# A change to a kernel

A Trainium2 kernel in raw Bass. Each change is traced through the code before it is run; then its result is given, and at the end why.

## The inputs

From the reference program:

~~~python
D_MODEL = 2048
BATCH = 1
SEQ = 256
DEPTH = 1
DEC_BATCH = 8
DEC_SEQ = 4
PAST_LEN = 256
PAGE_SIZE = 128
N_HEADS = 16
HEAD_DIM = 64
D_ATTN = N_HEADS * HEAD_DIM
D_CONV = 1024
CONV_W = 3
D_FF = ((8 * D_MODEL // 3 + 255) // 256) * 256
Q_BLOCK = 128
RMS_EPS = 1e-6
ATTN_SCALE = HEAD_DIM ** -0.5
FORGET_BIAS_INIT = 4.0
IN_SIZES = (D_ATTN, D_ATTN, D_ATTN, N_HEADS, D_CONV, D_CONV, D_CONV, D_MODEL, D_MODEL)
N_IN = sum(IN_SIZES)
kernel_name = "fox_shortconv_gated_hybrid_step"
_drawn_inputs = setup_inputs
def setup_inputs(seed: int = 0) -> dict:
    key = jax.random.key(seed)
    ks = jax.random.split(key, 24)
    n_pages = PAST_LEN // PAGE_SIZE
    n_pool = (DEC_BATCH * n_pages * 5) // 4
    nrm = lambda k, shape, s=1.0: jax.random.normal(k, shape, jnp.float32) * s
    page_table = jax.random.permutation(ks[0], n_pool)[:DEC_BATCH * n_pages]
    page_table = page_table.reshape(DEC_BATCH, n_pages).astype(jnp.int32)
    return {
        "x_prompt": nrm(ks[1], (BATCH, SEQ, D_MODEL)),
        "x_sample": nrm(ks[2], (DEC_BATCH, DEC_SEQ, D_MODEL)),
        "cache_k": nrm(ks[3], (DEPTH, n_pool, PAGE_SIZE, N_HEADS, HEAD_DIM)),
        "cache_v": nrm(ks[4], (DEPTH, n_pool, PAGE_SIZE, N_HEADS, HEAD_DIM)),
        "cache_logf": jax.nn.log_sigmoid(FORGET_BIAS_INIT + nrm(ks[5], (DEPTH, n_pool, PAGE_SIZE, N_HEADS), 0.5)),
        "state_conv": nrm(ks[6], (DEPTH, DEC_BATCH, CONV_W - 1, D_CONV)),
        "page_table": page_table,
        "c_prompt": nrm(ks[7], (BATCH, D_MODEL)),
        "c_sample": nrm(ks[8], (DEC_BATCH, D_MODEL)),
        "w_ada": nrm(ks[9], (DEPTH, D_MODEL, 6 * D_MODEL), 0.5 * D_MODEL ** -0.5),
        "b_ada": nrm(ks[10], (DEPTH, 6 * D_MODEL), 0.02),
        "g_pre1": 1.0 + nrm(ks[11], (DEPTH, D_MODEL), 0.02),
        "w_in": nrm(ks[12], (DEPTH, D_MODEL, N_IN), D_MODEL ** -0.5),
        "b_f": FORGET_BIAS_INIT + nrm(ks[13], (DEPTH, N_HEADS), 0.5),
        "w_conv": nrm(ks[14], (DEPTH, CONV_W, D_CONV), CONV_W ** -0.5),
        "w_oa": nrm(ks[15], (DEPTH, D_ATTN, D_MODEL), D_ATTN ** -0.5),
        "w_ob": nrm(ks[16], (DEPTH, D_CONV, D_MODEL), D_CONV ** -0.5),
        "w_o": nrm(ks[17], (DEPTH, D_MODEL, D_MODEL), D_MODEL ** -0.5),
        "g_post1": 1.0 + nrm(ks[18], (DEPTH, D_MODEL), 0.02),
        "g_pre2": 1.0 + nrm(ks[19], (DEPTH, D_MODEL), 0.02),
        "w_ffn_in": nrm(ks[20], (DEPTH, D_MODEL, 2 * D_FF), D_MODEL ** -0.5),
        "w_ffn_out": nrm(ks[21], (DEPTH, D_FF, D_MODEL), D_FF ** -0.5),
        "g_post2": 1.0 + nrm(ks[22], (DEPTH, D_MODEL), 0.02),
    }
def setup_inputs(seed=0):
    import zlib
    import numpy as np
    out = dict(_drawn_inputs(seed))
    spreads = {}
    factors = {'cache_logf': 8.0, 'g_post1': 8.0, 'g_pre2': 23.221, 'g_post2': 33.091}
    for name, (base, spread) in spreads.items():
        noise = np.random.default_rng([zlib.crc32(name.encode()), seed]).standard_normal(out[name].shape)
        drawn = base * np.exp(spread * noise) if base else spread * noise
        out[name] = __import__('jax').numpy.asarray(drawn.astype(out[name].dtype))
    for name, factor in factors.items():
        out[name] = (out[name] * factor).astype(out[name].dtype)
    return out
~~~

## The kernel

This version passes the check below. Parts that the changes do not touch are left out, as marked.

~~~python
from contextlib import ExitStack, contextmanager
import numpy as np
import concourse.bass as bass
import concourse.mybir as mybir
from concourse.alu_op_type import AluOpType as ALU
F32 = mybir.dt.float32
F32R = mybir.dt.float32r
I32 = mybir.dt.int32
ACT = mybir.ActivationFunctionType
AX = mybir.AxisListType
P = 128
EPS = 1e-6
# ... lines 13 to 17 left out
MT = SN // P
class Own:
    def __init__(self, eng, sem):
        self.eng, self.sem, self.n, self.turn = eng, sem, 0, 0
    def mark(self, ins):
        ins.then_inc(self.sem, 1)
        self.n += 1
# ... lines 25 to 27 left out
    def wait(self, n=None):
        self.eng.wait_ge(self.sem, (self.n if n is None else n) + self.turn)
    @contextmanager
    def loop(self, count, per):
        start = self.n
        with self.eng.Fori(0, count) as i:
            self.turn = i * per
            yield i
            assert self.n - start == per, (self.n - start, per)
        self.turn = 0
        self.n = start + per * count
def layer(nc, x_prompt, x_sample, cache_k, cache_v, cache_logf, state_conv, page_table, c_prompt,
# ... lines 40 to 42 left out
    _, TP, D = x_prompt.shape
    SB, ST, _ = x_sample.shape
    TS = SB * ST
    NT = TP + TS
    _, POOL, PAGE, H, DH = cache_k.shape
    NPG = page_table.shape[1]
    DA = H * DH
    DC = w_conv.shape[2]
# ... lines 51 to 54 left out
    KC = DC // P
# ... lines 56 to 60 left out
    assert PAGE == P and NPG == 2 and DH == 64 and TP == 2 * P and CW == 3 and KT == 16
    assert KA == 8 and KC == 8 and NT <= 512 and KF == 11 * SK and SB == 8 and ST == 4
# ... lines 63 to 65 left out
    CB, CC = CU + DC, CU + 2 * DC
    CGA = CU + 3 * DC
    CGB = CGA + D
    HALVES = DC // SN
# ... lines 70 to 87 left out
    assert N_UCB + ROUNDS == N_QKV
# ... lines 89 to 114 left out
    assert ADA_FIRST == 2 * SK + SPARE and F_ADA == 2 and (ADA_T - SPARE) * SN == 5 * D
# ... lines 116 to 129 left out
    CT = KA // 2
    ctx = ExitStack()
    with ctx:
        def sem(name):
            return ctx.enter_context(nc.semaphore(name))
        base = -(-nc.sbuf_base // 64) * 64
        at = [base]
        def place(name, shape, dt=F32, where=None):
            size = 4 * int(np.prod(shape[1:]))
            if where is None:
                where = at[0]
                at[0] += -(-size // 32) * 32
            assert where % 32 == 0, name
            return nc.alloc_sbuf_tensor_at(name, shape, dt, offset=where)
        ident = place("ident", [P, P])
        ones = place("ones", [P, TP])
        mask_q = place("mask_q", [P, TP])
        sqr = place("sqr", [P, NT])
        vecT = place("vecT", [P, 4 * KT + CW * KC])
        bT = place("bT", [P, NMOD * KT])
        mods = place("mods", [P, NMOD * KT, NC])
        modA = place("modA", [P, KT, NC])
        modG = place("modG", [P, KT, NC])
        cT = place("cT", [P, KT, 32])
        sel = place("sel", [H, KA, 2 * ST])
        sel4 = place("sel4", [ST, 4, ST])
        c4 = place("c4", [ST, ST])
        selq = place("selq", [32 + ST, CT, 32])
        cq = place("cq", [H, TS])
        lf = place("lf", [H, NT])
        lfr = place("lfr", [P, 3, H])
        bf = place("bf", [H, 1])
        small = place("small", [P, 16])
        table = place("table", [1, SB * NPG], I32)
        ada_sb = place("ada_sb", [P, SN])
        rstd = place("rstd", [P, NT])
        lfc = place("lfc", [P, SB, NPG, H], where=at[0] - -(-4 * NT // 32) * 32)
        raw = [place(f"raw{s}", [P, SK, SN]) for s in range(RAW)]
        off_split = at[0]
        w_hi, w_lo = zip(*[(place(f"w_hi{s}", [P, SK, SN], F32R), place(f"w_lo{s}", [P, SK, SN], F32R))
                           for s in range(SPLIT)])
        xT = place("xT", [P, KT, NT])
        off_act = at[0]
        a_hi = place("a_hi", [P, KT, NT], F32R)
        a_lo = place("a_lo", [P, KT, NT], F32R)
        R = at[0]
        top = nc.sbuf_usable_end
        assert R + RAW * SK * SN * 4 + 4 * KA * NT * 4 + 4672 <= top
        B_ACT8 = KA * NT * 4
        ada = [place(f"ada{s}", [P, SK, SN], where=R + s * SK * SN * 4) for s in range(RAW)]
        o_qkv = R + RAW * SK * SN * 4
        qT = place("qT", [P, KA, NT], where=o_qkv)
        kT = place("kT", [P, KA, NT], where=o_qkv + B_ACT8)
        vT = place("vT", [P, KA, NT], where=o_qkv + 2 * B_ACT8)
        yT = place("yT", [P, KC, NT], where=o_qkv + 3 * B_ACT8)
        tail = o_qkv + 4 * B_ACT8
        sq4 = place("sq4", [P, SK, NT], where=tail)
        x_rows = place("x_rows", [P, 3, D], where=off_split)
        c_rows = place("c_rows", [NC, D], where=off_split + 3 * D * 4)
        squares = place("squares", [P, D], where=off_act)
        diag = place("diag", [P, 3, P], where=off_act + D * 4 + 1024 + DC * 4)
        c_sig = place("c_sig", [P, KT, NC], where=off_act + D * 4 + 1024 + DC * 4 + 3 * P * 4)
        assert D * 4 + 1024 + DC * 4 + 3 * P * 4 + KT * NC * 4 <= KT * NT * 4
        vec_rows = place("vec_rows", [4 * KT + CW * KC, P], where=off_act + D * 4)
        b_rows = place("b_rows", [NMOD * KT, P], where=off_act + D * 4 + 512)
        st_rows = place("st_rows", [SB * 2, DC], where=off_act + D * 4 + 1024)
        xn = [place(f"xn{j}", [P, SK, NT], where=o_qkv + j * SK * NT * 4) for j in range(2)]
        o = o_qkv
        z_p = place("z_p", [P, KC, CW - 1 + TP], where=o); o += KC * (CW - 1 + TP) * 4
        z_s = place("z_s", [P, KC, SB, CW - 1 + ST], where=o); o += KC * SB * (CW - 1 + ST) * 4
        u_t = place("u_t", [P, MT, NT], where=o); o += MT * NT * 4
        conv = place("conv", [P, MT, NT], where=o); o += MT * NT * 4
        acc_C = place("acc_C", [P, MT, NT], where=o - MT * NT * 4)
        acc_B = place("acc_B", [P, MT, NT], where=tail)
        acc_u1 = place("acc_u1", [P, MT, NT], where=o_qkv + 3 * B_ACT8)
        acc_C1 = place("acc_C1", [P, MT, NT], where=o_qkv + 3 * B_ACT8 + MT * NT * 4)
        acc_B1 = place("acc_B1", [P, MT, NT], where=o); o += MT * NT * 4
        acc_half = (u_t, acc_C, acc_B, acc_u1, acc_C1, acc_B1)
        lfz = place("lfz", [H, NT], where=o); o += NT * 4
        lfe = place("lfe", [H, NT], where=o); o += NT * 4
# ... lines 210 to 218 stand in the diff
        upto = place("upto", [P, TP], where=R + 3 * DA * 4)
        after = place("after", [P, P], where=R + 3 * DA * 4 + TP * 4)
        suf = [place(f"suf{j}", [P, SB * NPG // 2, CT, 2, 4 * ST], where=x)
               for j, x in ((0, R + 3 * DA * 4 + (TP + P) * 4), (1, tail))]
        assert 3 * DA * 4 + (TP + P) * 4 + SB * NPG * P * 2 <= 2 * B_ACT8 and tail + SB * NPG * P * 2 <= top
        w = R + 2 * B_ACT8
        bias_s = place("bias_s", [P, SB, KEYS], where=w); w += SB * KEYS * 4
        q_bd = place("q_bd", [P, CT, 80], where=w); w += CT * 80 * 4
        ncum = place("ncum", [DH + H, 3 * P], F32R, where=w); w += 3 * P * 4
        pick = place("pick", [DH + H, H], F32R, where=w); w += H * 4
        newk = place("newk", [32 + ST, TS], where=w); w += TS * 4
        assert w <= o_qkv, (w, o_qkv)
        w = off_split
        KTs = [place(f"KTs{j}", [P, KA, KEYS], where=x) for j, x in ((0, w), (1, o_qkv + 2 * B_ACT8))]
        v_rows = [place("v_rows0", [P, 2, 512], where=w + KA * KEYS * 4)]
        assert KA * KEYS * 4 + 2 * 512 * 4 <= 2 * SK * SN * 4
        w = off_split + 2 * SK * SN * 4
        v_rows.append(place("v_rows1", [P, 2, 512], where=w)); w += 2 * 512 * 4
        v_new = place("v_new", [TS, DA], where=w); w += DA * 4
        pT_s = place("pT_s", [P, 3 * P], where=w); w += 3 * P * 4
        pT_p = [place(f"pT_p{j}", [P, 3 * P], where=w + j * 3 * P * 4) for j in range(2)]; w += 6 * P * 4
        s_s = place("s_s", [P, KEYS], where=w); w += KEYS * 4
        assert w <= off_split + 2 * SPLIT * SK * SN * 4, w - off_split
        w = tail
        s_p = [place(f"s_p{j}", [P, 3 * P], where=w + j * 3 * P * 4) for j in range(2)]; w += 6 * P * 4
        o_s = place("o_s", [P, 2 * P], where=w); w += 2 * P * 4
        assert w <= top
        y_hi = place("y_hi", [P, KC, NT], F32R, where=o_qkv)
        y_lo = place("y_lo", [P, KC, NT], F32R, where=o_qkv + B_ACT8)
        m_T = place("m_T", [P, KT, NT], where=o_qkv + 2 * B_ACT8)
        gate_a = place("gate_a", [P, MT, NT], where=R + 2 * B_ACT8)
        gate_b = place("gate_b", [P, MT, NT], where=R + 2 * B_ACT8 + MT * NT * 4)
        r_T = place("r_T", [P, KT, NT], where=R)
        sq4b = place("sq4b", [P, SK, NT], where=off_act + (KT - SK) * NT * 4)
        x1A = place("x1A", [P, KT, NT], where=off_act + KT * NT * 4)
        ada_o = [place(f"ada_o{s}", [P, SK, SN], where=R + KT * NT * 4 + s * SK * SN * 4) for s in range(RAW)]
        assert R + KT * NT * 4 + RAW * SK * SN * 4 <= o_qkv + 2 * B_ACT8
        ada_t = [place(f"ada_t{s}", [P, SK, SN], where=o_qkv + 2 * B_ACT8 + s * SK * SN * 4) for s in range(2)]
        ada_t += ada_o[2:4]
        assert o_qkv + 2 * B_ACT8 + 2 * SK * SN * 4 <= tail
        hid = place("hid", [P, KF, NT], where=R)
        f_T = place("f_T", [P, KT, NT], where=R + KF * NT * 4)
        assert KF * NT * 4 + KT * NT * 4 <= tail - R
        sg = place("sg", [P, MT, NT], where=tail)
        y_rows = place("y_rows", [P, 3, D], where=R)
        bank = [ctx.enter_context(nc.psum_tensor(f"bank{b}", [P, 512], F32)) for b in range(8)]
        s_c, s_rows, s_bf, s_x, s_wf, s_table, s_lfc = (sem(n) for n in (
            "c_in", "rows_in", "bf_in", "x_in", "wf_in", "table_in", "lfc_in"))
        raw_full = [sem(f"raw_full{s}") for s in range(RAW)]
        ada_full = [sem(f"ada_full{s}") for s in range(RAW)]
        ada_right = [sem(f"ada_right{s}") for s in range(RAW)]
        ada_t_full = [sem(f"ada_t_full{s}") for s in range(RAW)]
        s_out, s_kout = sem("out_done"), sem("kout_done")
        raw_turn, mm_turn, ada_turn, bank_turn = (sem(n) for n in (
            "raw_turn", "mm_turn", "ada_turn", "bank_turn"))
        hi_done = sem("hi_done")
        act_hi, act_lo = sem("act_hi"), sem("act_lo")
        consts, c_sigm, c_silu, cT_ps, cT_ready = (sem(n) for n in (
            "consts", "c_sigm", "c_silu", "cT_ps", "cT_ready"))
        rows_ps, vec_ready, x_ps = sem("rows_ps"), sem("vec_ready"), sem("x_ps")
        ada_copied, ada_T, ada_mods = (sem(n) for n in ("ada_copied", "ada_T", "ada_mods"))
        sq_done, sqr_done, ms_ps, ms_done, root_done, x1_done, x1A_done, f_done = (sem(n) for n in (
            "sq_done", "sqr_done", "ms_ps", "ms_done", "root_done", "x1_done", "x1A_done", "f_done"))
        rstd_ready, eps_done = sem("rstd_ready"), sem("eps_done")
        sumsq_done, diag_done, diag_ps = sem("sumsq_done"), sem("diag_done"), sem("diag_ps")
        x_upd, x_early, early_lo, x_act = sem("x_upd"), sem("x_early"), sem("early_lo"), sem("x_act")
        gate_done, m_done = sem("gate_done"), sem("m_done")
        f_ps, f_z, f_ln, f_lf, lfr_ps, lfr_done, cum_ps, cum_done = (sem(n) for n in (
            "f_ps", "f_z", "f_ln", "f_lf", "lfr_ps", "lfr_done", "cum_ps", "cum_done"))
        s_zout = sem("zout_done")
        fixed, newk_ready, pool_sel, sums_ready = (sem(n) for n in ("fixed", "newk_ready", "pool_sel", "sums_ready"))
        z_ready, z_ps, z_out = sem("z_ready"), sem("z_ps"), sem("z_out")
        y_made = sem("y_made")
        rowT_ps, rowT_a, rowT_d, suf_ps, suf_done, sufT_ps, sufT_done = (sem(n) for n in (
            "rowT_ps", "rowT_a", "rowT_d", "suf_ps", "suf_done", "sufT_ps", "sufT_done"))
        S_ps, S_max, S_exp, S_norm, PT_ps, PT_out, O_ps, O_hi, O_lo = (
            sem(n) for n in ("S_ps", "S_max", "S_exp", "S_norm", "PT_ps", "PT_out", "O_ps", "O_hi", "O_lo"))
        sK_ps, sK_a, sK_d, sK_new, sQ, sS_ps, sS_max, sS_exp, sS_norm, sP_ps, sP_out, sO_sb, sOT, sO_hi, sO_lo = (
            sem(n) for n in ("sK_ps", "sK_a", "sK_d", "sK_new", "sQ", "sS_ps", "sS_max", "sS_exp", "sS_norm",
                             "sP_ps", "sP_out", "sO_sb", "sOT", "sO_hi", "sO_lo"))
# ... lines 299 to 491 left out
        def _(pe):
# ... lines 493 to 534 left out
            def turn_rows_in():
                pe.wait_ge(s_rows, 16 * 7)
                nv, nb = 4 * KT + CW * KC, NMOD * KT
                pe.transpose(bank[5][:, 0:nv], vec_rows[:, :], ident[0:nv, 0:nv])
                pe.transpose(bank[5][:, P:P + nb], b_rows[:, :], ident[0:nb, 0:nb])
                for kt in range(KC):
# ... lines 541 to 646 left out
            def turn_z():
                pe.wait_ge(z_ready, 1)
                pe.wait_ge(f_z, 1)
                for kt in range(KC):
                    mm = pe.transpose(bank[6 + kt // 4][0:2 + 2 * SB, (kt % 4) * P:(kt % 4) * P + P],
                                      z_end[:, kt, :], ident[:, :])
# ... lines 653 to 965 left out
        def _(act):
# ... lines 967 to 978 left out
            act.dma_start(vec_rows[4 * KT:4 * KT + CW * KC, :],
# ... lines 980 to 1231 left out
            def mix_turn(i, last, first=False):
                for t in range(PER_MIX):
# ... lines 1234 to 1237 left out
                    if first and t == 4:
                        act.wait_ge(S_ps, 2 * SB)
                        act.wait_ge(sQ, SB)
                        for c in range(2):
                            split_act(yT, SK * c, y_hi, SK * c)
# ... lines 1243 to 1364 left out
        def _(dve):
            own = Own(dve, own_dve)
            tt, ts, stt = nc.vector.tensor_tensor, nc.vector.tensor_scalar, nc.vector.scalar_tensor_tensor
            def split_lo(n, s, buf):
                dve.wait_ge(hi_done, n + 1)
                tt(w_lo[buf][:, :, :], raw[s][:, :, :], w_hi[buf][:, :, :].bitcast(F32),
# ... lines 1371 to 1385 left out
            tt(cT[:, :, 0:NC], bank[6][:, 0:KT * NC].rearrange("p (k r) -> p k r", k=KT), c_sig[:, :, :],
               ALU.mult).then_inc(cT_ready, 1)
            def copy_rows_in():
                dve.wait_ge(rows_ps, 1)
                nv, nb = 4 * KT + CW * KC, NMOD * KT
                own.mark(nc.vector.tensor_copy(vecT[:, :], bank[5][:, 0:nv]))
                own.mark(nc.vector.tensor_copy(bT[:, :], bank[5][:, P:P + nb]))
                nc.vector.tensor_copy(st_T[:, :, :, :], bank[5][:, 2 * P:2 * P + KC * SB * 2].rearrange(
                    "p (k s t) -> p k s t", k=KC, s=SB)).then_inc(vec_ready, 1)
# ... lines 1395 to 1397 left out
            def refine_root(n):
                dve.wait_ge(root_done, n)
                own.wait()
                own.mark(tt(sq4[:, 0, :], sq4[:, 1, :], rstd[:, :], ALU.mult))
                own.wait()
                own.mark(tt(sq4[:, 0, :], sq4[:, 0, :], rstd[:, :], ALU.mult))
                own.wait()
                stt(rstd[:, :], sq4[:, 0, :], 1.5, rstd[:, :], ALU.add, ALU.mult).then_inc(rstd_ready, 1)
                dve.wait_ge(rstd_ready, n)
            def first_root():
                dve.wait_ge(sumsq_done, 4)
                ts(small[:, 0:3], small[:, 12:15], 1.0 / D, EPS, ALU.mult, ALU.add).then_inc(ms_done, 1)
                dve.wait_ge(root_done, 1)
                own.mark(tt(small[:, 6:9], small[:, 0:3], small[:, 3:6], ALU.mult))
                own.wait()
                own.mark(tt(small[:, 6:9], small[:, 6:9], small[:, 3:6], ALU.mult))
                own.wait()
                own.mark(ts(small[:, 6:9], small[:, 6:9], -0.5, 1.5, ALU.mult, ALU.add))
                own.wait()
                own.mark(tt(small[:, 6:9], small[:, 6:9], small[:, 3:6], ALU.mult))
                own.wait()
                for b in range(3):
                    ins = ts(diag[:, b, :], ident[:, :], small[:, 6 + b:7 + b], None, ALU.mult)
# ... lines 1421 to 1425 left out
            def inverse_root(n, sums):
                dve.wait_ge(ms_ps, sums)
                dve.wait_ge(ms_done, n)
                own.mark(ts(sq4[:, 1, :], bank[7][:, 0:NT], -0.5 / D, None, ALU.mult))
# ... lines 1430 to 1435 left out
            def add_bias(lo_, hi_):
                own.mark(tt(mods[:, lo_:hi_, :], mods[:, lo_:hi_, :],
                            bT[:, lo_:hi_].unsqueeze(2).broadcast_to([P, hi_ - lo_, NC]), ALU.add))
                own.wait()
            def scaled(dst, g0, part, plus, k0=0, k1=KT):
                own.mark(stt(dst[:, k0:k1, :], mods[:, part * KT + k0:part * KT + k1, :], plus,
                             vecT[:, g0 + k0:g0 + k1].unsqueeze(2).broadcast_to([P, k1 - k0, NC]), ALU.add, ALU.mult))
                own.wait()
            def split_act_lo(n, src, kt, hi, lo, kd):
                dve.wait_ge(act_hi, n + 1)
                tt(lo[:, kd:kd + SK, :], src[:, bass.ds(kt, SK), :], hi[:, kd:kd + SK, :].bitcast(F32),
                   ALU.subtract).then_inc(act_lo, 1)
            def prepare_scale(visit, c, a0=0, a1=SK):
# ... lines 1449 to 1452 left out
                for a in range(a0, a1):
                    own.mark(stt(xn[c % 2][:, a, 0:TP], xT[:, SK * c + a, 0:TP], modA[:, SK * c + a, 0:1],
                                 rstd[:, 0:TP], ALU.mult, ALU.mult))
                v = xn[c % 2][:, a0:a1, TP:NT]
                own.mark(tt(v, xT[:, k0:k1, TP:NT], rstd[:, TP:NT].unsqueeze(1).broadcast_to([P, a1 - a0, TS]),
                            ALU.mult))
                own.wait()
                v = seqs(v, a1 - a0)
                own.mark(tt(v, v, cond(modA, k0, a1 - a0), ALU.mult))
            def prepare_shift(visit, c, a0=0, a1=SK):
# ... lines 1463 to 1466 left out
                ins = tt(v, v, cond(mods, k0, a1 - a0), ALU.add)
# ... lines 1468 to 1473 left out
            def h_lo(c, h=None):
                k0 = SK * c
                for a0 in range(0, SK, PIECE) if h is None else (PIECE * h,):
# ... lines 1477 to 1480 left out
                    ins = tt(a_lo[:, k0 + a0:k0 + a0 + PIECE, TP:NT], xn[c % 2][:, a0:a0 + PIECE, TP:NT],
# ... lines 1482 to 1490 left out
            def split_round(n):
# ... lines 1492 to 1495 left out
                tt(w_lo[n % SPLIT][:, 0:HALF, :], raw[n % RAW][:, 0:HALF, :],
                   w_hi[n % SPLIT][:, 0:HALF, :].bitcast(F32), ALU.subtract).then_inc(raw_turn, 1)
            def later_round(n):
                dst = acc_half[round_of(n)[0]]
                if n in (EARLY, 2 * EARLY + 2):
                    dve.wait_ge(bank_turn, BT + MT * (G_UCB + n + 1))
                for mt in range(MT):
                    groups_done(N_UCB + n, mt)
                    tt(dst[:, mt, :], bank[mt][:, 0:NT], dst[:, mt, :], ALU.add).then_inc(bank_turn, 1)
# ... lines 1505 to 1521 left out
            prepare_scale(2, 0, HALF, SK)
            add_early(3)
            prepare_shift(3, 0, HALF, SK)
            h_lo(0, 1)
            for n in range(EARLY, 2 * EARLY):
                split_round(n)
                if n > EARLY:
                    later_round(n - 1)
            split_round(2 * EARLY)
            later_round(2 * EARLY - 1)
            split_round(2 * EARLY + 1)
            add_first(4)
            prepare_scale(4, 1)
            split_round(2 * EARLY + 2)
            add_first(5)
            prepare_shift(5, 1)
            h_lo(1)
            split_round(2 * EARLY + 3)
            for c in (1, 2):
                n = EARLY + CUT * c
                later_round(n)
                split_round(n + 2)
                later_round(n + 1)
                split_round(n + 3)
                add_first(2 * c + 4)
                later_round(n + 2)
                prepare_scale(2 * c + 4, c + 1)
                split_round(n + 4)
                later_round(n + 3)
                split_round(n + 5)
                add_first(2 * c + 5)
                prepare_shift(2 * c + 5, c + 1)
                later_round(n + 4)
                h_lo(c + 1)
                split_round(n + 6)
                later_round(n + 5)
                split_round(n + 7)
            dve.wait_ge(act_lo, 4)
            own.mark(nc.vector.memset(z_p[:, :, 0:CW - 1], 0.0))
            own.mark(nc.vector.tensor_copy(z_s[:, :, :, 0:CW - 1],
                                           st_T[:, :, :, :]))
            def make_z(half, u, C, n):
                dve.wait_ge(bank_turn, BT + MT * (G_UCB + n + 2))
                own.wait()
                for mt in range(MT):
                    kt = MT * half + mt
                    own.mark(tt(z_p[:, kt, CW - 1:CW - 1 + TP], C[:, mt, 0:TP], u[:, mt, 0:TP], ALU.mult))
                    own.mark(tt(z_s[:, kt, :, CW - 1:CW - 1 + ST], C[:, mt, TP:NT].rearrange("p (s t) -> p s t", s=SB),
                                u[:, mt, TP:NT].rearrange("p (s t) -> p s t", s=SB), ALU.mult))
                own.wait()
            def conv_taps(kt, mt, wc):
                c_p = conv[:, mt, 0:TP]
                c_s = conv[:, mt, TP:NT].rearrange("p (s t) -> p s t", s=SB)
                def z_at(tap):
                    return (z_p[:, kt, tap:tap + TP].rearrange("p a n -> p (a n)"),
                            z_s[:, kt, :, tap:tap + ST].rearrange("p a s t -> p (a s) t"))
                zp0, zs0 = z_at(0)
                own.mark(ts(c_p, zp0, wc(0), None, ALU.mult))
                own.mark(ts(c_s, zs0, wc(0), None, ALU.mult))
                for tap in (1, 2):
                    zp, zs = z_at(tap)
                    own.wait()
                    own.mark(stt(c_p, zp, wc(tap), c_p, ALU.mult, ALU.add))
                    own.mark(stt(c_s, zs, wc(tap), c_s, ALU.mult, ALU.add))
            def conv_tile(half, mt):
                kt = MT * half + mt
                conv_taps(bass.ds(kt, 1), mt, lambda tap: vecT[:, 4 * KT + tap * KC + kt:4 * KT + tap * KC + kt + 1])
            n = EARLY + 3 * CUT
            later_round(n)
            split_round(n + 2)
            later_round(n + 1)
            split_round(n + 3)
            later_round(n + 2)
            split_round(n + 4)
            add_ada(A_B1, A_B1)
            make_z(0, u_t, acc_C, n + 2)
            later_round(n + 3)
            split_round(n + 5)
            conv_tile(0, 0)
            conv_tile(0, 1)
# ... lines 1602 to 1617 stand in the diff
            for a in range(1, SK):
                own.wait()
                own.mark(tt(lfz[:, :], bank[6][32 * a:32 * a + H, 0:NT], lfz[:, :], ALU.add))
            own.wait()
            own.mark(ts(lfe[:, :], lfz[:, :], -1.0, None, ALU.mult))
            own.wait()
            tt(lfe[:, :], lfe[:, :], lfz[:, :], ALU.min).then_inc(f_z, 1)
            dve.wait_ge(f_ln, 1)
            stt(lf[:, :], lfz[:, :], 0.0, lfe[:, :], ALU.min, ALU.subtract).then_inc(f_lf, 1)
            def copy_z():
                dve.wait_ge(z_ps, 1)
                own.mark(nc.vector.tensor_copy(z_rows[:, 0:512], bank[6][0:2 + 2 * SB, :]))
                nc.vector.tensor_copy(z_rows[:, 512:DC], bank[7][0:2 + 2 * SB, :]).then_inc(z_out, 1)
            def copy_lf():
                dve.wait_ge(lfr_ps, 1)
                for b in range(3):
                    rows = min(P, NT - b * P)
                    ins = nc.vector.tensor_copy(lfr[0:rows, b, :], bank[6][0:rows, H * b:H * b + H])
                ins.then_inc(lfr_done, 1)
            def new_sums():
                lfs = lf[:, TP:NT].rearrange("p (s t) -> p s t", s=SB)
                cqs = cq[:, :].rearrange("p (s t) -> p s t", s=SB)
                own.mark(nc.vector.tensor_copy(cqs[:, :, 0:1], lfs[:, :, 0:1]))
                for t in range(1, ST):
                    own.wait()
                    own.mark(tt(cqs[:, :, t:t + 1], cqs[:, :, t - 1:t], lfs[:, :, t:t + 1], ALU.add))
                own.wait()
            def copy_sums():
                dve.wait_ge(suf_ps, 1)
                dve.wait_ge(sums_ready, 1)
                n = SB * NPG * H // 2
                for j in range(2):
                    rows = suf[j][:, :, :, 0, :].rearrange("p s c (q t) -> p (s c) q t", t=ST)
                    src = bank[7][:, n * j:n * j + n].rearrange("p (s q) -> p s q", q=4)
                    ins = nc.vector.tensor_copy(rows, src.unsqueeze(3).broadcast_to([P, n // 4, 4, ST]))
                ins.then_inc(suf_done, 1)
                dve.wait_ge(cum_ps, 1)
                own.mark(nc.vector.memset(ncum[:, :].bitcast(F32), 0.0))
                own.mark(nc.vector.tensor_copy(pick[:, :], ident[0:DH + H, 0:H]))
                own.wait()
                own.mark(nc.vector.tensor_copy(pick[DH:DH + H, :], ident[DH:DH + H, DH:DH + H]))
                for c0, c1 in ((0, 0), (P, 0), (TP, P)):
                    own.mark(ts(ncum[0:H, c0:c0 + P], bank[6][0:H, c1:c1 + P], -1.0, None, ALU.mult))
                own.wait()
                for c0, c1 in ((0, 0), (P, 0), (TP, P)):
                    own.mark(stt(ncum[DH:DH + H, c0:c0 + P], bank[6][0:H, c1:c1 + P], -1.0,
                                 ncum[0:H, c0:c0 + P].bitcast(F32), ALU.mult, ALU.subtract))
                for s in range(SB):
                    at_ = slice(PAST + ST * s, PAST + ST * s + ST)
                    own.mark(nc.vector.tensor_copy(bias_s[:, s, at_], bank[7][:, at_]))
                own.wait()
                dve.sem_inc(cum_done, 1)
            def copy_KT(s, n):
                if s >= SB:
                    return
                dve.wait_ge(sK_ps, 4 * s + n + 1)
                if s == 0:
                    groups_done(N_QKV + QKV - 2, MT - 1)
                if s == 1:
                    dve.wait_ge(rowT_ps, len(ROWS))
                if s > 1:
                    dve.wait_ge(sS_ps, s - 1)
                nc.vector.tensor_copy(KTs[s % 2][:, 4:8, (n // 2) * P:(n // 2) * P + P],
                                      bank[5][:, :].rearrange("p (f n) -> p f n", f=4)).then_inc(sK_d, 1)
            for u in range(QKV):
# ... lines 1683 to 1692 stand in the diff
                        if mt < MT - 1:
                            own.mark(ins)
                    ins.then_inc(y_made, 1)
                if u - 1 in ADA_AT:
                    ga = A_QKV + ADA_AT.index(u - 1)
                    add_ada(ga, ga)
                if u == 1:
                    copy_z()
                if u == 4:
                    copy_lf()
                    new_sums()
                if u == 19:
                    dve.wait_ge(fixed, 1)
                    ts(newk[0:H, :], cq[:, :], -1.0, None, ALU.mult).then_inc(newk_ready, 1)
                    add_bias(2 * KT, 3 * KT)
                    scaled(modG, KT, 2, 0.0)
                if u == 20:
                    copy_sums()
                    copy_row(dve, nc.vector.tensor_copy, 1)
                if u == 22:
                    copy_row(dve, nc.vector.tensor_copy, 3)
                    copy_row(dve, nc.vector.tensor_copy, 5)
            copy_KT(0, 1)
            copy_KT(0, 3)
            copy_row(dve, nc.vector.tensor_copy, 7)
            def max_head(s, j):
                if s >= SB:
                    return
                dve.wait_ge(S_ps, 2 * s + j + 1)
                if s > 0:
                    dve.wait_ge(PT_ps, 2 * s + j - 1)
                own.mark(nc.vector.tensor_tensor_reduce(
                    s_p[j][:, 0:P], bank[j][:, 0:P], mask_q[:, P:TP], 1.0, MASKED, ALU.add, ALU.max,
                    small[:, 4 * j:4 * j + 1]))
                own.mark(nc.vector.tensor_tensor_reduce(
                    s_p[j][:, P:3 * P], bank[j][:, P:3 * P], mask_q[:, :], 1.0, MASKED, ALU.add, ALU.max,
                    small[:, 4 * j + 1:4 * j + 2]))
                own.wait()
                ts(small[:, 4 * j:4 * j + 2], small[:, 4 * j:4 * j + 2], -1.0, None, ALU.mult).then_inc(S_max, 1)
            def norm_head(s, j):
                dve.wait_ge(S_exp, 2 * s + j + 1)
                own.mark(nc.vector.reciprocal(small[:, 4 * j + 2:4 * j + 4], small[:, 4 * j + 2:4 * j + 4]))
                own.wait()
                own.mark(ts(s_p[j][:, 0:P], s_p[j][:, 0:P], small[:, 4 * j + 2:4 * j + 3], None, ALU.mult))
                ts(s_p[j][:, P:3 * P], s_p[j][:, P:3 * P], small[:, 4 * j + 3:4 * j + 4], None,
                   ALU.mult).then_inc(S_norm, 1)
            def max_sample(s):
                dve.wait_ge(sS_ps, s + 1)
                if s > 0:
                    dve.wait_ge(sP_ps, s)
                else:
                    dve.wait_ge(sufT_done, 1)
                own.mark(nc.vector.tensor_tensor_reduce(
                    s_s[:, :], bank[6][:, 0:KEYS], bias_s[:, s, :], 1.0, MASKED, ALU.add, ALU.max, small[:, 8:9]))
                own.wait()
                ts(small[:, 8:9], small[:, 8:9], -1.0, None, ALU.mult).then_inc(sS_max, 1)
            def norm_sample(s):
                dve.wait_ge(sS_exp, s + 1)
                own.mark(nc.vector.reciprocal(small[:, 9:10], small[:, 9:10]))
                own.wait()
                ts(s_s[:, :], s_s[:, :], small[:, 9:10], None, ALU.mult).then_inc(sS_norm, 1)
            def pair_lo(s):
                if s < 0:
                    return
                dve.wait_ge(O_hi, s + 1)
                tt(o_lo[:, s, 0:TP], bank[3][:, 0:TP], o_hi[:, s, 0:TP].bitcast(F32), ALU.subtract).then_inc(O_lo, 1)
            def sample_lo(s):
                if s < 0:
                    return
                dve.wait_ge(sO_hi, s + 1)
                for e in range(2):
                    rows, src = sample_out(e)
                    ins = tt(sample_cols(o_lo, rows, s), src, sample_cols(o_hi, rows, s).bitcast(F32), ALU.subtract)
                ins.then_inc(sO_lo, 1)
            dve.wait_ge(s_zout, 32)
            max_head(0, 0)
            max_head(0, 1)
            max_sample(0)
            copy_row(dve, nc.vector.tensor_copy, 9)
            norm_head(0, 0)
# ... lines 1773 to 1791 left out
            def mix_turn(i, last, first=False):
                for t in range(PER_MIX):
# ... lines 1794 to 1797 left out
                    if first and t == 4:
                        for c in range(2):
                            split_act_lo(H_HI + c, yT, SK * c, y_hi, y_lo, SK * c)
                    if t == 5:
                        for mt in range(MT):
                            groups_done(n, mt)
                            tt(m_T[:, bass.ds(MT * i + mt, 1), :].rearrange("p a n -> p (a n)"), bank[mt][:, 0:NT],
                               gate_a[:, mt, :], ALU.mult).then_inc(bank_turn, 1)
# ... lines 1806 to 1808 left out
                    if t == 11:
                        for mt in range(MT):
                            groups_done(n, mt)
                            tt(gate_b[:, mt, :], bank[mt][:, 0:NT], gate_b[:, mt, :], ALU.mult).then_inc(bank_turn, 1)
                        dve.wait_ge(bank_turn, BT + MT * (G_MIX + 4 * i + 3 + 2))
                        m = m_T[:, bass.ds(MT * i, MT), :]
                        tt(m, m, gate_b[:, :, :], ALU.add).then_inc(m_done, 1)
# ... lines 1816 to 1819 left out
            def add_square(mt, squares, sums):
                dve.wait_ge(sq_done, squares)
                dve.wait_ge(sqr_done, sums)
                tt(sqr[:, :], sqr[:, :], sq4[:, mt, :], ALU.add).then_inc(sqr_done, 1)
            def gate_samples(dst, c):
                v = seqs(dst[:, SK * c:SK * c + SK, TP:NT], SK)
                own.mark(tt(v, v, cond(modG, SK * c, SK), ALU.mult))
# ... lines 1827 to 1853 left out
            def add_normed(src, done, before_last):
                def times(p):
# ... lines 1856 to 1860 left out
                    own.mark(tt(v, v, rstd[:, :].unsqueeze(1).broadcast_to([P, PIECE, NT]), ALU.mult))
# ... lines 1862 to 1864 left out
                for p in range(PIECES):
                    more = times(p + 1) if p + 1 < PIECES else None
                    own.wait(scaled_to)
                    tt(piece(xT, p), piece(xT, p), piece(src, p), ALU.add).then_inc(done, 1)
                    scaled_to = more
            def h2_lo(p):
# ... lines 1871 to 1875 left out
                ins = tt(a_lo[:, k0:k0 + PIECE, TP:NT], x1A[:, k0:k0 + PIECE, TP:NT],
# ... lines 1877 to 1885 left out
            for c in range(4):
                v = seqs(x1A[:, SK * c:SK * c + SK, TP:NT], SK)
                own.mark(tt(v, seqs(xT[:, SK * c:SK * c + SK, TP:NT], SK), cond(modA, SK * c, SK), ALU.mult))
            inverse_root(3, M_X1 + PIECES)
            own.wait()
            def h2_times_rstd(p):
# ... lines 1892 to 1894 left out
                own.mark(tt(v, v, rstd[:, :].unsqueeze(1).broadcast_to([P, PIECE, NT]), ALU.mult))
                own.wait()
                v = x1A[:, k0:k0 + PIECE, TP:NT].rearrange("p k (s t) -> p k s t", s=SB)
                tt(v, v, mods[:, 3 * KT + k0:3 * KT + k0 + PIECE, 1:NC].unsqueeze(3).broadcast_to(
# ... lines 1899 to 1904 left out
            def f1_turn(i, first=False, last=False, ga=None):
                for t in range(PER_F1):
# ... lines 1907 to 1920 left out
                    if t == 3:
                        for mt in range(MT):
                            dve.wait_ge(gate_done, MT * i + mt + 1)
                            tt(sg[:, mt, :], bank[mt][:, 0:NT], sg[:, mt, :], ALU.mult).then_inc(bank_turn, 1)
# ... lines 1925 to 1927 left out
                    if t == 7:
                        for mt in range(MT):
                            groups_done(n, mt)
                            tt(hid[:, bass.ds(MT * i + mt, 1), :].rearrange("p a n -> p (a n)"),
                               bank[mt][:, 0:NT], sg[:, mt, :], ALU.mult).then_inc(bank_turn, 1)
# ... lines 1933 to 2051 left out
def kernel(**inputs):
# ... lines 2053 to 2061 left out
    SB, ST, _ = arrays["in_x_sample"].shape
    L, _, _, H, DH = arrays["in_cache_k"].shape
    _, _, CP, DC = arrays["in_state_conv"].shape
    outs = [(B, T, D), (SB, ST, D), (L, B, T, H, DH), (L, B, T, H, DH), (L, B, T, H), (L, B, CP, DC),
            (L, SB, ST, H, DH), (L, SB, ST, H, DH), (L, SB, ST, H), (L, SB, CP, DC)]
# ... lines 2067 to 2071 left out
~~~

## The check

Each version is built for the chip and then run in the instruction-level simulator with its race detector on. The run must end, and the outputs must be finite and agree with the reference within bounds. A version can fail by a data race, a semaphore race, a deadlock, NaN or inf, wrong values, a read of memory that it has not written, or a refusal by the build. The simulator fills memory that was never written with NaN and refuses most reads of bytes that still belong to an earlier tile.

## Change 1, to the kernel above

~~~diff
--- before.py
+++ after.py
@@ -210,9 +210,9 @@
         st_T = place("st_T", [P, KC, SB, 2], where=o); o += KC * SB * 2 * 4
         wf = place("wf", [P, KT, H], where=o); o += KT * H * 4
         assert o <= o_qkv + 3 * B_ACT8
-        z_end = place("z_end", [P, KC, 2 + 2 * SB], where=tail)
+        z_end = place("z_end", [P, KC, 2 + 2 * SB], where=tail + MT * NT * 4)
         z_rows = place("z_rows", [2 + 2 * SB, DC], where=tail + 576)
-        assert tail + 576 + DC * 4 <= top
+        assert tail + 576 + DC * 4 <= top and tail + MT * NT * 4 + 576 <= top
         o_hi = place("o_hi", [P, KA, NT], F32R, where=R)
         o_lo = place("o_lo", [P, KA, NT], F32R, where=R + B_ACT8)
         k_rows = place("k_rows", [P, 3, DA], where=R)
@@ -1602,16 +1602,10 @@
             later_round(n + 4)
             split_round(n + 6)
             make_z(1, acc_u1, acc_C1, n + 4)
-            later_round(n + 5)
-            conv_tile(0, 2)
-            conv_tile(0, 3)
-            own.wait()
-            for mt in range(MT):
-                own.mark(tt(yT[:, mt, :], acc_B[:, mt, :], conv[:, mt, :], ALU.mult))
-            own.wait()
             own.mark(nc.vector.tensor_copy(z_end[:, :, 0:2], z_p[:, :, TP:TP + 2]))
             nc.vector.tensor_copy(z_end[:, :, 2:2 + 2 * SB].rearrange("p k (s t) -> p k s t", s=SB),
                                   z_s[:, :, :, ST:ST + 2]).then_inc(z_ready, 1)
+            later_round(n + 5)
             dve.wait_ge(s_bf, 16)
             dve.wait_ge(f_ps, 1)
             own.mark(ts(lfz[:, :], bank[6][0:H, 0:NT], bf[:, 0:1], None, ALU.add))
@@ -1683,10 +1677,17 @@
                 n = N_QKV + u
                 if u < QKV - 1:
                     split_lo(n + 1, (u + 1) % RAW, (u + 1) % SPLIT)
-                if u < 2:
-                    conv_tile(1, 2 * u)
-                    conv_tile(1, 2 * u + 1)
-                if u == 2:
+                if u == 0:
+                    conv_tile(0, 2)
+                    conv_tile(0, 3)
+                    own.wait()
+                    for mt in range(MT):
+                        own.mark(tt(yT[:, mt, :], acc_B[:, mt, :], conv[:, mt, :], ALU.mult))
+                    own.wait()
+                if 1 <= u <= 2:
+                    conv_tile(1, 2 * u - 2)
+                    conv_tile(1, 2 * u - 1)
+                if u == 3:
                     own.wait()
                     for mt in range(MT):
                         ins = tt(yT[:, MT + mt, :], acc_B1[:, mt, :], conv[:, mt, :], ALU.mult)
~~~

### Trace

1. Hunks, in the diff's order.
 - Placement: `z_end` moves from `tail` to `tail + MT * NT * 4`; the assert gains `tail + MT * NT * 4 + 576 <= top`.
 - Vector stream before the QKV loop: `later_round(n + 5)` moves below the two `z_end` copies. `conv_tile(0, 2)`, `conv_tile(0, 3)`, the first-half `yT` product and two `own.wait()` leave.
 - QKV loop: those enter at `u == 0`; `conv_tile(1, ·)` moves from u = 0, 1 to u = 1, 2; the second-half product with `y_made` moves from u = 2 to u = 3.

2. Sizes. NT = 256 + 32 = 288. D_FF = 5632, so KF = 44 and SK = 4. DC = 1024 with two halves gives SN = 512 and MT = 4. `acc_B` is 4 * 288 * 4 = 4608 bytes at tail+0..4608. `z_end` is 8 * 18 * 4 = 576 bytes, now tail+4608..5184. `z_rows` is 4096 bytes at tail+576..4672.

3. Does the new `z_end` fit? The fixed part from `ident` to `rstd` adds up to 512 + 1024 + 1024 + 1152 + 352 + 384 + 3456 + 576 + 576 + 2048 + 256 + 64 + 32 + 512 + 128 + 1152 + 192 + 32 + 64 + 64 + 2048 + 1152 = 16800, taking NC = 9 and NMOD = 6. With RAW = 4 (`ada_t` has two own slots plus `ada_o[2:4]`) `raw` adds 32768, giving 49568. SPLIT = 2 adds 32768 (82336), which `x_rows` plus `c_rows` (24576 + 8192) fill exactly. `xT` adds 18432 (100768), `a_hi` and `a_lo` 36864, so R = base + 137632. `o_qkv` = base + 170400, `tail` = base + 207264. The new end is base + 212448; the old one was base + 211936. The Trainium skill's page "SBUF — State Buffer" gives about 208 KiB usable after the descriptor scratch; 208 KiB is 212992. That leaves 544 bytes less the base. The exact `nc.sbuf_base` and `nc.sbuf_usable_end` are not printed, so the sum favours fitting without proving it.

4. `z_end` and `z_rows` share tail+4608..4672, the last 16 columns of `z_rows`. Can `copy_z` overwrite `z_end` before its transposes have read it? `copy_z` begins with `dve.wait_ge(z_ps, 1)`; its column-1008..1023 writes come in its second copy, behind that wait. The increment lines of `turn_z` are left out, but `z_ps` already had to follow all the transposes, since `copy_z` reads both their banks. The overlap is write-after-read, ordered by that wait. Nothing else printed reaches tail+4608: `sq4` and `sg` end at 4608, `s_p` at 3072, `suf1` and `o_s` at 4096.

5. `acc_B` now lives until u = 0. Who writes tail+0..4608 before then? The old `z_end` at `tail` would have; it has moved away. `z_rows` covers tail+576..4608, and `copy_z` runs at `u == 1`. The `u == 0` block ends with `own.wait()` after marking every product, so the reads of `acc_B` are complete first. The Vector engine writes `suf[1]` at u = 20 and `s_p` after `dve.wait_ge(s_zout, 32)`. The longer lifetime holds.

6. Are `z_p` and `z_s` complete when `z_end` is copied without the removed waits? `make_z(1, ...)` marks every product and ends in its own `own.wait()`, and half 0 ended the same way. The copies directly follow it. The removed waits protected `yT` against `conv`, and `z_end` against `acc_B` reads at the same address; neither is needed at this place now.

7. `later_round(n + 5)` after `z_ready`: can the move make a circle? The two copies wait on nothing outside the Vector engine. `turn_z` needs `z_ready` and `f_z`; `f_z` still comes after `later_round(n + 5)`, as before. The round count on `bank_turn` keeps its order. No circle forms here.

8. The convolution by hand. Before the loop, tiles (0,0) and (0,1) write `conv[:, 0:2]`. At u = 0, tiles 2 and 3 write `conv[:, 2:4]`, then `own.wait()`, four products into `yT[:, 0:4]`, `own.wait()`. At u = 1, `2 * u - 2` and `2 * u - 1` are 0 and 1; at u = 2 they are 2 and 3. Each first overwrites a `conv` tile whose product was waited for at u = 0. At u = 3 `own.wait()` covers the last taps, then `acc_B1` times `conv` goes into `yT[:, 4:8]`. All eight tiles occur exactly once.

9. Aliases of the moved writes. `acc_C` has the address of `conv`; `make_z(0)` finished with it before tile (0,0). `acc_u1` and `acc_C1` fill the two halves of `yT`; `make_z(1)` waited for its reads before either half is written. `acc_B` must hold its sum: `make_z(1)` waits `bank_turn` through round n + 4. With `acc_half` in order, `acc_B` belongs to n + 2; and since the old product also followed n + 5, `later_round(n + 5)` still precedes the new place. `acc_B1` is read at u = 3, after many later own waits on the in-order Vector queue.

10. `z_p`, `z_s`, `u_t`, `conv` and `acc_B1` lie over `qT`, `kT` and `vT` (offsets 0..8256, ..9792, ..14400, ..19008, ..23616 from `o_qkv`). Can a Q result land on `z_p` before u = 2 ends? The printed Vector loop evacuates no QKV bank, so that is on another engine, whose lines are left out. `y_made` is the semaphore published after the last `conv` product, and it is still incremented once, after every read of those buffers. With six 512-column slabs of four rounds each, slab 0 cannot finish before round u = 3 has been multiplied.

11. Could the consumer of `y_made` block the Vector engine at u = 3? There `split_lo(n + 1, ...)` runs first and waits `hi_done` for round 4. A circle needs a Scalar wait on `y_made` ahead of the high split of round 4. An evacuation of slab 0 needs round 3's matmuls, which need `split_lo` of round 3 at u = 2; the natural place is at or after unit 3's high split. The wait's line is left out, so this remains a limited risk, not a finding.

12. `copy_z` at u = 1 and `copy_lf` at u = 4 depend on `z_ready`, `f_z` and `f_lf`, all issued before the loop. The delayed arithmetic only pushes them later. The moved operands keep their shapes, dtypes and SBUF homes, so no new operand form arises.

13. Weighing. No printed line shows a fault. The riskiest new access is the read of `acc_B` at u = 0 next to `z_rows` and `z_end`; the `own.wait()` closing that block and `dve.wait_ge(z_ps, 1)` close it. What remains open is 544 bytes minus the base in the assert, and the unseen wait on `y_made`. The forecast is that the version passes, with a refused space assert or a hang at u = 3 as the lesser possibilities.

Verdict before the run: it passes the check (chance of passing: 79 in 100).

### Result

The version passed the check. It also gave the right result on a Trainium2 chip.

## Why change 1 passed

A near version read memory that it had not written, or went out of bounds:

~~~text
RuntimeError: Attempt to read data for sbuf tensor acc_B_107 (id: 64) accessed memory that's potentially conflicting with
  - z_end_115 (line 143, 
~~~

From that version to this one:

~~~diff
--- before.py
+++ after.py
@@ -211,7 +211,7 @@
         wf = place("wf", [P, KT, H], where=o); o += KT * H * 4
         assert o <= o_qkv + 3 * B_ACT8
-        z_end = place("z_end", [P, KC, 2 + 2 * SB], where=tail)
+        z_end = place("z_end", [P, KC, 2 + 2 * SB], where=tail + MT * NT * 4)
         z_rows = place("z_rows", [2 + 2 * SB, DC], where=tail + 576)
-        assert tail + 576 + DC * 4 <= top
+        assert tail + 576 + DC * 4 <= top and tail + MT * NT * 4 + 576 <= top
         o_hi = place("o_hi", [P, KA, NT], F32R, where=R)
         o_lo = place("o_lo", [P, KA, NT], F32R, where=R + B_ACT8)
~~~

The delicate place is `acc_B`. The change moves its last read, the product into `yT[:, mt, :]`, from before the `z_end` copies to `u == 0`, after them. `acc_B` is placed at `tail` and takes 4 * 288 * 4 = 4608 bytes. With `z_end` at `tail`, its 576 bytes would replace the start of `acc_B` before that product reads it.

`z_end = place("z_end", ..., where=tail + MT * NT * 4)` prevents this: `z_end` begins at tail+4608, where `acc_B` ends. The near version differs from this one only in that placement and its assert. Its message names a read of `acc_B` that conflicts with `z_end`, the two buffers that shared `tail`. The former order protected them: the product and an `own.wait()` stood before the copies. The deciding rule, that most reads of bytes now held by another tensor are refused, comes from the message and the stated check.

The new place makes one overlap, tail+4608 to tail+4672, with the end of `z_rows`. `copy_z` writes there only after `dve.wait_ge(z_ps, 1)`; the increment is in left-out lines, likely after the transposes that read `z_end`. `z_rows` also covers most of `acc_B`, but `copy_z` runs at `u == 1`, after the product's `own.wait()`.

The trace in hindsight. Step 5 decided it: it says the old `z_end` at `tail` would have written over `acc_B` "before then", which is the near version's failure, and it places `copy_z` after the product. Step 4 handled the new 64-byte overlap with `z_rows`. No step that bears on the outcome is proven false. Step 12's "only pushes them later" does not fit `copy_z`: the change puts it ahead of `conv_tile(1, 2)` and `conv_tile(1, 3)` in the Vector queue, where it stood behind them before; its wait on `z_ps` orders it either way.

Steps 3, 4, 10 and 11 rested partly on left-out lines or unprinted values: the base and the usable end, the `z_ps` increment, the Q evacuation, and the wait on `y_made`. The passing run settles that the space assert holds and that the later `y_made` causes no hang; the chip's right result agrees. The sums recount: 16800 fixed bytes, `tail` at base + 207264, new end at base + 212448.

To carry over. When a read is delayed past a write to another buffer, compare the byte ranges of the two placements: an alias that was safe in the old order needs a new address, or the write has to move behind the read as well. Then check what the new address overlaps and which wait orders those accesses.
